# A change to a kernel

A Trainium2 kernel in raw Bass. Each change is traced through the code before it is run; then its result is given, and at the end why.

## The inputs

From the reference program:

~~~python
D_MODEL = 1024
BATCH = 1
SEQ = 256
DEPTH = 2
GRID_W = 64
CTX_LEN = 256
N_EVEN = (DEPTH + 1) // 2
N_ODD = DEPTH // 2
EPS = 1e-6
A_CH = D_MODEL // 2
CONV_K = 31
B_CH = D_MODEL // 2
B_HEADS = 8
B_HD = B_CH // B_HEADS
CHUNK = 128
IN_E = 2 * A_CH + 2 * B_CH
QK_NOPE = 128
QK_ROPE = 64
V_HD = 128
MLA_HEADS = D_MODEL // V_HD
Q_RANK = 384
KV_RANK = 256
IN_O = Q_RANK + KV_RANK + QK_ROPE
ROPE_AXIS = QK_ROPE // 2
ROPE_FREQS = ROPE_AXIS // 2
ROPE_BASE = 10000.0
Q_BLOCK = 128
ATTN_SCALE = (QK_NOPE + QK_ROPE) ** -0.5
D_FF = 2816
N_EXPERTS = 8
TOP_K = 2
D_EXPERT = 3584
DEPTH_2 = 1
HEAD_DIM = 64
ATTN_SCALE_2 = HEAD_DIM ** -0.5
SWA_HEADS = 8
SWA_KV_HEADS = 2
SWA_WINDOW = 128
SWA_Q = SWA_HEADS * HEAD_DIM
SWA_KV = SWA_KV_HEADS * HEAD_DIM
SSM_WIDTH = 512
SSM_GROUP = 16
SSM_GROUPS = SSM_WIDTH // SSM_GROUP
SSM_STATE = 64
DT_MIN = 0.001
DT_MAX = 0.1
MOBA_HEADS = 8
MOBA_KV_HEADS = 2
MOBA_BLOCK = 256
MOBA_TOPK = 3
MOBA_Q_CHUNK = 64
MOBA_Q = MOBA_HEADS * HEAD_DIM
def setup_inputs(seed=0):
    out = dict(first_inputs(seed))
    for name, value in second_inputs(seed + 1).items():
        if name != "x":
            out[name + "_2"] = value
    return out
def setup_inputs(seed=0):
    import zlib
    import numpy as np
    out = dict(_drawn_inputs(seed))
    spreads = {}
    factors = {'e_conv_b': 8.0,
     'e_ln_a_g': 7.093,
     'e_ln_a_b': 7.167,
     'e_ln_v_g': 8.0,
     'e_ln_v_b': 8.0,
     'e_b_s': 8.0,
     'o_g_q': 8.0,
     'o_g_kv': 8.0,
     'norm_mix_2': 5.911,
     'sinks_2': 77.425,
     'lam_re_2': 64.0,
     'lam_im_2': 37.52,
     'log_step_2': 39.384,
     'b_re_2': 52.28,
     'b_im_2': 53.024,
     'c_re_2': 52.872,
     'c_im_2': 51.68,
     'norm_ffn_2': 8.721,
     'norm_final_2': 22.541}
    for name, (base, spread) in spreads.items():
        noise = np.random.default_rng([zlib.crc32(name.encode()), seed]).standard_normal(out[name].shape)
        drawn = base * np.exp(spread * noise) if base else spread * noise
        out[name] = __import__('jax').numpy.asarray(drawn.astype(out[name].dtype))
    for name, factor in factors.items():
        out[name] = (out[name] * factor).astype(out[name].dtype)
    return out
~~~

## The kernel

This version passes the check below. Parts that the changes do not touch are left out, as marked.

~~~python
from contextlib import ExitStack
import numpy as np
import concourse.bass as bass
from concourse import mybir
F32 = mybir.dt.float32
F32R = mybir.dt.float32r
I32 = mybir.dt.int32
ALU = mybir.AluOpType
ACT = mybir.ActivationFunctionType
AX = mybir.AxisListType.X
P = 128
D = 1024
T = 256
KT = D // P
DEPTH = 2
EPS = 1e-6
# ... lines 17 to 22 left out
MLA_SCALE = (NOPE + ROPE) ** -0.5
D_FF = 2816
# ... lines 25 to 29 left out
N_HEAVY, N_LIGHT = 5, 3
SPARE = 4
N_ITEMS = N_EXPERTS + SPARE
PAIRS = 2
# ... lines 34 to 44 left out
N_ADA = 24
# ... lines 46 to 69 left out
ADA_FIRST = 4
COL_GROUPS = 4
Z_GROUPS = 16
TAPS_PER_GROUP = 6
def ada_after(m):
    first, last = (ADA_FIRST + max(0, (N_ADA - ADA_FIRST) * (n - 2) // (Z_GROUPS - 2)) for n in (m, m + 1))
# ... lines 76 to 101 left out
def half_used(half):
    return FU_UP + FU_DOWN * (half + 1) + SPLIT
# ... lines 104 to 114 left out
CONST_COLS, N_CONST = columns([("ident", P), ("tri", P), ("iota", P), ("iota8", 8), ("swa_dist", 384),
                               ("moba_dist", 384), ("rot", ROPE), ("cos", T), ("sin", T)])
PARAM_COLS, N_PARAM = columns([("c", 16), ("norm_g", 32), ("b_ada", 96), ("final_g", 8), ("norm_mix", 8),
                               ("norm_ffn", 8), ("norm_final", 8), ("conv_b", 4), ("ln_a_g", 4),
                               ("ln_a_b", 4), ("d_skip", 4), ("g_q", 3), ("g_kv", 2), ("conv_w", 4 * CONV_K),
                               ("lam_re", 16), ("lam_im", 16), ("log_step", 16), ("sinks", 8),
# ... lines 121 to 128 stand in the diff
    return sum(kt for kt, _, mod in NORMS[:n] if mod)
X_MIX0, X_FFN0, X_MIX1, X_MOE, X_MIX2, X_FFN2 = (KT * i for i in range(1, 7))
# ... lines 131 to 143 left out
def build(nc, A, out):
    with ExitStack() as ctx:
        def sb(name, *shape, dt=F32):
            return ctx.enter_context(nc.sbuf_tensor(name, list(shape), dt))
        def sem(name):
            return ctx.enter_context(nc.semaphore(name))
# ... lines 150 to 169 left out
        s_ada_cols = sem("ada_cols")
        s_mod_ready = sem("mod_ready")
# ... lines 172 to 177 stand in the diff
        s_z_ready = sem("z_ready")
        s_mh_hi = sem("mh_hi")
# ... lines 180 to 210 left out
        s_ffn_used = sem("ffn_used")
# ... lines 212 to 237 left out
        s_gap_exp = sem("gap_exp")
# ... lines 239 to 256 left out
        s_down_zero = sem("down_zero")
# ... lines 258 to 261 left out
        s_y_ready = sem("y_ready")
        s_y_added = sem("y_added")
        s_y_zero = sem("y_zero")
# ... lines 265 to 302 left out
        psum = ctx.enter_context(nc.psum_tensor("psum", [P, 8, 512], F32))
        def bank(b):
            return psum[:, b, :]
        def bank2(b):
            return psum[:, b, :].rearrange("p (s t) -> p s t", s=2)
        with nc.sbuf_tensor("ring", [P, RING, SLOT], F32) as ring:
            pass
        ring_r = sb("ring_r", P, RING, SLOT, dt=F32R)
        X = sb("X", P, 2, KT, T)
        with nc.sbuf_tensor("H", [P, 2, KT, T], F32) as H:
            pass
        H_lo = sb("H_lo", P, 2, KT, T, dt=F32R)
        const = sb("const", P, N_CONST)
        param = sb("param", P, N_PARAM)
        ones = sb("ones", P, P)
# ... lines 318 to 323 stand in the diff
        def ctx_half(t):
            return t[:, 1].rearrange("p k t -> p (k t)").rearrange("p (i c) -> p i c", i=SSM_TILES)
        def cn(name):
            a, b = CONST_COLS[name]
            return const[:, a:b]
        def pr(name):
            a, b = PARAM_COLS[name]
            return param[:, a:b]
        ident = cn("ident")
# ... lines 333 to 341 left out
        with nc.sbuf_tensor("region", [P, REGION], F32) as region:
            pass
        region_r = sb("region_r", P, REGION, dt=F32R)
        def reg(at, *shape):
            return placed(region, at, shape)
# ... lines 347 to 383 left out
        sq_ffn = reg(0, KT, 512)
# ... lines 385 to 394 left out
        v_tok = reg(14592, 4, D)
        o_T = reg(18688, KT, T)
        rot_t = reg(20736, KT, T)
        h_hi, h_lo = reg_r(0, 2, D), reg_r(2048, 2, D)
        x_hi, x_lo = reg_r(4096, KT, P), reg_r(5120, KT, P)
# ... lines 400 to 405 stand in the diff
        put = reg(22784, 2, P)
        pick = reg_r(23040, 2, P)
        y_T = reg(23296, KT, T)
# ... lines 409 to 415 left out
        rot_re, rot_im = ctx_half(X), ctx_half(H)
# ... lines 417 to 431 left out
        sq2 = reg(9728, KT, T)
# ... lines 433 to 446 left out
        logits, work8, eq8 = sm(48, 2, 8), sm(64, 2, 8), sm(80, 2, 8)
        first8, second8 = sm(96, 2, 8), sm(112, 2, 8)
        mask8, gate8, rank8 = sm(128, 2, 8), sm(144, 2, 8), sm(160, 2, 8)
        top1, top2, where1, gap, g1, g2 = (sm(176 + 2 * i, 2) for i in range(6))
# ... lines 451 to 463 left out
        def out_unit(q, memory=ring):
            half, n, kk = 1 - q // 4, (q % 4) // 2, q % 2
# ... lines 466 to 473 left out
        def _(sp):
            sp.dma_start(const[:, :], A["const"]).then_inc(s_small_in, 16)
            sp.dma_start(param[:, :], A["param"]).then_inc(s_small_in, 16)
            sp.dma_start(X[:, :, :, :], A["x"].rearrange("p (s k t) -> p s k t", s=2, k=KT)).then_inc(s_x_in, 16)
            def put_in(n, dst, src):
                sp.dma_start(dst, src).then_inc(w_in[n % RING], 16)
            def ada(n, layer, c):
                put_in(n, slot(n), cols(A["w_ada"][layer], c, 512))
            for n in range(N_ADA):
                if n == ADA_FIRST:
                    sp.wait_ge(s_norm_sum, 1)
# ... lines 485 to 513 left out
            for q in range(6):
                r0 = 1024 * (q % 3)
                r1 = min(r0 + 1024, D_FF)
# ... lines 517 to 557 left out
            n_light = sp.value_load(item_list[0:1, N_ITEMS:N_ITEMS + 1], min_val=1, max_val=1 + SPARE)
# ... lines 559 to 561 left out
            def put_in2(n, dst, src):
                sp.dma_start(dst, src).then_inc(w2_in[n % RING], 16)
            w_in_cols = {C2_A: 512, C2_B: 1024, C2_QA: 0, C2_QM: 1536}
            sp.wait_ge(s_x_updated, X_MIX1 + 1)
# ... lines 566 to 589 left out
            sp.wait_ge(s_h_ready, tiles_before(N_END2) + KT)
            sp.dma_start(out, H[:, 0, :, :].rearrange("p k t -> p (k t)")).then_inc(s_out_stored, 16)
            sp.wait_ge(s_out_stored, 16)
        @block.tensor
        def _(pe):
            def group(dst, pairs, arriving=None):
                for i, (lhsT, rhs) in enumerate(pairs):
                    if arriving is not None:
                        pe.wait_ge(s_h_ready, tiles_before(arriving) + i + 1)
                    mm = pe.matmul(dst, lhsT, rhs, start=(i == 0), stop=(i == len(pairs) - 1))
                return mm
            def product(out, parts, start, stop):
                for n, (a_hi, a_lo, b_hi, b_lo) in enumerate(parts):
                    first, last = start and n == 0, stop and n == len(parts) - 1
                    pe.matmul(out, a_hi, b_hi, start=first, stop=False)
# ... lines 605 to 607 left out
            def norm(n, squares):
                kt, sets, _ = NORMS[n]
# ... lines 610 to 618 stand in the diff
            pe.wait_ge(s_small_in, 32)
            pe.wait_ge(s_ones_ready, 1)
            norm(N_MIX0, sq)
# ... lines 622 to 640 left out
            pe.wait_ge(s_norm_std, 1)
# ... lines 642 to 646 left out
            for m in range(Z_GROUPS):
# ... lines 648 to 657 left out
                else:
# ... lines 659 to 663 left out
                    for k in range(KT):
                        if m == 0:
                            pe.wait_ge(s_h_ready, tiles_before(N_MIX0) + k + 1)
# ... lines 667 to 692 left out
            for q in range(8):
                half, n, kk = 1 - q // 4, (q % 4) // 2, q % 2
# ... lines 695 to 703 left out
                for i in range(4):
                    c = slice(i * P, (i + 1) * P)
                    for k in range(2):
                        at = 4 * half + 2 * kk + k
                        mm = product(bank(4 * n + i), [(w[:, k, c], v[:, k, c], cat_hi[:, at, :], cat_lo(at))],
                                     q in (0, 2) and k == 0, q in (5, 7) and k == 1)
                    if q in (5, 7):
# ... lines 711 to 719 stand in the diff
                    pe.wait_ge(s_ffn_free, 2 * c + i + 1)
                    for u in range(FU_PAIR):
                        pe.wait_ge(s_ffn_lo, 8 * c + FU_PAIR * i + u + 1)
                        if cs == 0 and i == 0:
                            pe.wait_ge(s_h_ready, tiles_before(N_FFN0) + 2 * u + 2)
                        w = [v[:, u, :].rearrange("p (k n) -> p k n", k=2) for v in (fw_hi, fw_lo)]
                        for k in range(2):
                            for m in range(2):
                                t = slice(P * m, P * m + P)
                                mm = product(bank2(b + m), [(w[0][:, k, t], w[1][:, k, t],
                                                             f_hi[:, :, 2 * u + k, :], f_lo[:, :, 2 * u + k, :])],
                                             u == 0 and k == 0, u == FU_PAIR - 1 and k == 1)
                        mm.then_inc(s_ffn_used, 1)
# ... lines 733 to 737 left out
            for half in range(2):
                pe.wait_ge(s_ffn_free, FT + 2 + half)
                for k in range(FT):
                    u = FU_UP + FU_DOWN * half + k
                    pe.wait_ge(s_ffn_lo, u + 1)
                    for i in range(4):
                        t = slice(P * i, P * i + P)
                        mm = product(bank(4 * (1 - half) + i), [(fw_hi[:, u % SPLIT, t], fw_lo[:, u % SPLIT, t],
# ... lines 746 to 752 stand in the diff
            for i in range(2):
                group(bank2(i), [(slot(n, KT, 320)[:, k, i * P:(i + 1) * P], H[:, :, k, :]) for k in range(KT)],
                      None if i else N_MIX1).then_inc(s_lat_ready, 1)
            group(bank2(2)[0:64], [(slot(n, KT, 320)[:, k, 256:320], H[:, :, k, :]) for k in range(KT)]
# ... lines 757 to 759 left out
            for i in range(3):
                group(bank(3 + i)[:, 0:T], [(slot(n, KT, Q_RANK)[:, k, i * P:(i + 1) * P], H[:, 0, k, :]) for k in range(KT)]
# ... lines 762 to 765 left out
            pe.matmul(psum[0:64, 2, 0:T], cn("rot")[0:64, :], k_pe[0:64, 0, :], start=True, stop=True).then_inc(s_rot_ready, 1)
# ... lines 767 to 843 left out
            pe.wait_ge(s_x_updated, X_MIX1)
            pe.sem_inc(s_quarter_used, SPLIT)
            norm(N_MOE, sq_moe)
            for t in range(2):
                mm = group(bank(0)[:, 8 * t:8 * t + 8], [(H[:, 0, k, t * P:(t + 1) * P],
                           pr("router").rearrange("p (k e) -> p k e", k=KT)[:, k, :]) for k in range(KT)],
                           None if t else N_MOE)
            mm.then_inc(s_logits_ready, 1)
            for i in range(4):
                for j in range(4):
                    t, k = divmod(4 * i + j, KT)
                    mm = pe.transpose(psum[:, 1 + i, j * P:(j + 1) * P], H[:, 0, k, t * P:(t + 1) * P], ident)
                mm.then_inc(s_htok_t, 1)
            pe.wait_ge(s_masks_ready, 1)
# ... lines 858 to 863 stand in the diff
                    for j in range(4):
                        k = 4 * b + j
                        mm = group(psum[:, b, j * P:(j + 1) * P],
# ... lines 867 to 872 stand in the diff
            def expert(it, light=None):
# ... lines 874 to 892 left out
                def scatter():
                    pe.wait_ge(s_ye_sb, 2 * it + 2)
                    for b in range(4):
# ... lines 896 to 898 left out
                        mm.then_inc(s_y_ready, 1)
# ... lines 900 to 902 left out
                for q in range(QUARTERS):
                    b = q % SPLIT
                    pe.wait_ge(s_split_lo, QUARTERS * it + q + 1)
                    if q < UP_QUARTERS:
# ... lines 907 to 915 left out
                        for i in range(2):
                            if j < WIDE_UPS:
                                k, to, first, last = 4 * part + q % 4, 2 * mat + i, True, True
                            else:
                                k, to, first, last = 2 * (q % 4) + i, 2 * mat, i == 0, i == 1
# ... lines 921 to 940 left out
                        gather(it + 1)
# ... lines 942 to 951 stand in the diff
            with pe.Fori(2 * PAIRS, PAIRS + N_HEAVY) as it:
                expert(it)
            pe.wait_ge(s_items_ready, 2)
            n_light = pe.value_load(item_list[0:1, N_ITEMS:N_ITEMS + 1], min_val=1, max_val=1 + SPARE)
            with pe.Fori(0, n_light) as i:
                expert(i + PAIRS + N_HEAVY, i + PAIRS)
            pe.wait_ge(s_ye_sb, 2 * (n_light + PAIRS + N_HEAVY) + 2)
            pe.wait_ge(s_put_sb, n_light + PAIRS + N_HEAVY)
            for b in range(4):
                for j in range(2):
# ... lines 962 to 970 stand in the diff
                    pe.wait_ge(w2_in[n % RING], 16 * (n // RING + 1))
                if t == 1:
                    pe.wait_ge(s_norm_std, N_MIX2 + 1)
# ... lines 974 to 976 left out
                if kind == "feat":
                    mm = group(b[:, 0:T], [(w[:, k, c:c + P], H[:, 0, k, :]) for k in range(KT)])
                elif kind == "dup":
                    for half in range(2):
# ... lines 981 to 1089 left out
            pe.wait_ge(s_x_updated, X_MIX2)
# ... lines 1091 to 1114 left out
            pe.wait_ge(s_norm_std, N_FFN2 + 1)
# ... lines 1116 to 1127 left out
            pe.wait_ge(s_x_updated, X_FFN2)
# ... lines 1129 to 1132 left out
        def down_unit(half, k):
            return slot(CH_DOWN + 3 * half + k // 8)[:, k % 8, :]
# ... lines 1135 to 1137 left out
        def ff2_unit(d, k):
            return slot(C2_FF2 + d, 4, D)[:, k, :]
        def norm_place(n):
# ... lines 1141 to 1157 stand in the diff
                for k in range(kt):
                    act.wait_ge(s_norm_scaled, modulated_before(n) + k + 1)
                    for s in range(sets):
                        a = act.activation(H[:, s, k, :], H[:, s, k, :], ACT.Identity, bias=mod[:, layer, at + k, s:s + 1])
                    a.then_inc(s_h_ready, 1)
            def updated(base):
                return lambda k: act.wait_ge(s_x_updated, base + k + 1)
# ... lines 1165 to 1169 left out
            act.activation(silu_c[:, :, 0:2], pr("c").rearrange("p (k s) -> p k s", k=KT), ACT.Silu).then_inc(s_silu_c, 1)
            act.activation(scr[:, 0, :], pr("log_step"), ACT.Exp).then_inc(s_ssm_theta, 1)
# ... lines 1172 to 1175 left out
            act.activation(scr[:, 3, :], scr[:, 2, :], ACT.Sin, scale=0.5).then_inc(s_ssm_sin, 1)
            norm(N_MIX0, X, sq, lambda k: act.wait_ge(s_x_in, 16), D)
# ... lines 1178 to 1199 left out
            for m in range(Z_GROUPS):
                i, part = z_group(m)
                if part == 0:
                    act.wait_ge(s_z_ready, m + 1)
                    act.activation(gated(i), bank2(2 * (i % 2)), ACT.Sigmoid).then_inc(s_sig_ready, 1)
# ... lines 1205 to 1215 left out
                if m == Z_GROUPS - 2:
                    act.wait_ge(s_v_var, 1)
                    act.activation(v_rs, v_mv[:, :, 1], ACT.Sqrt, bias=EPS).then_inc(s_v_std, 1)
                    act.wait_ge(s_lna_sum, 1)
                    act.activation(rstd[:, 1, :], bank(LNA_BANK), ACT.Copy, scale=1.0 / 512).then_inc(s_lna_mean, 1)
# ... lines 1221 to 1226 left out
            for i in range(4):
                act.wait_ge(s_lna_centered, i + 1)
                act.activation(lna_sq[:, i, :], conv_out[:, i, :], ACT.Square).then_inc(s_lna_sq, 1)
# ... lines 1230 to 1235 left out
            act.activation(rstd[:, 0, :], bank(LNA_BANK), ACT.Sqrt, bias=EPS, scale=1.0 / 512).then_inc(s_lna_std, 1)
            for i in range(4):
                act.wait_ge(s_lna_scaled, i + 1)
                act.activation(conv_out[:, i, :], conv_out[:, i, :], ACT.Silu, bias=pr("ln_a_b")[:, i:i + 1],
                               scale=pr("ln_a_g")[:, i:i + 1])
# ... lines 1241 to 1245 left out
            def ffn_hi(c, cs, u):
                act.wait_ge(s_ffn_used, 8 * c + u + 1)
# ... lines 1248 to 1254 left out
            for k in range(KT):
                act.wait_ge(s_norm_scaled, modulated_before(N_FFN0) + k + 1)
# ... lines 1257 to 1259 left out
            def ffn_silu(p, ps):
                act.wait_ge(s_ffn_used, pair_used(p))
# ... lines 1262 to 1275 left out
            for half in range(2):
                for k in range(FT):
                    u = FU_UP + FU_DOWN * half + k
                    n = CH_DOWN + 3 * half + k // 8
                    if k % 8 == 0:
                        act.wait_ge(w_in[n % RING], landed(n))
                    act.wait_ge(s_ffn_used, u + 1)
                    act.wait_ge(s_ffn_free, k + 1 + 3)
                    act.activation(g_hi[:, u % SPLIT, :], ffn_h[:, k, :], ACT.Copy)
# ... lines 1285 to 1291 stand in the diff
                dst = kv_lat[:, :, i, :] if i < 2 else k_pe[0:64, :, :]
                act.activation(dst, bank2(i) if i < 2 else bank2(2)[0:64], ACT.Copy).then_inc(s_lat_sb, 1)
# ... lines 1294 to 1296 left out
            norm(N_KV, kv_lat, sq, turned_over, KV_RANK)
            norm(N_Q, q_lat, sq, turned_over, Q_RANK)
            for h in range(MLA_HEADS):
                act.wait_ge(s_kn_ready, h + 1)
                act.activation(k_n[:, h, :, :], bank2(h % 4), ACT.Copy).then_inc(s_kn_sb, 1)
# ... lines 1302 to 1306 left out
            for u in range(UNITS + 3):
                if u < UNITS:
# ... lines 1309 to 1311 left out
                    act.activation(probs[:, u % 3, :], bank(u % 3), ACT.Exp, bias=neg_max[:, u % 4:u % 4 + 1],
                                   scale=MLA_SCALE, accum_out=row_sum[:, u % 4:u % 4 + 1]).then_inc(s_exp_ready, 1)
# ... lines 1314 to 1330 left out
            act.activation(g2, gap, ACT.Exp).then_inc(s_gap_exp, 1)
# ... lines 1332 to 1375 left out
            act.wait_ge(s_down_zero, 1)
            with act.Fori(0, PAIRS) as i:
                expert(2 * i)
                expert(2 * i + 1, i)
            with act.Fori(2 * PAIRS, PAIRS + N_HEAVY) as it:
                expert(it)
            act.wait_ge(s_items_ready, 2)
            n_light = act.value_load(item_list[0:1, N_ITEMS:N_ITEMS + 1], min_val=1, max_val=1 + SPARE)
            with act.Fori(0, n_light) as i:
# ... lines 1385 to 1392 stand in the diff
                act.wait_ge(s_proj_ready, t + 1)
                src = bank(6 + t % 2)[:, 0:T]
                if kind == "tok":
                    a = act.activation(places[name].rearrange("p a b -> p (a b)"), src, ACT.Copy)
                else:
                    a = act.activation(places[name][:, i, :], src, ACT.Sigmoid if name == "gate" else ACT.Copy)
                a.then_inc(s_proj_sb, 1)
            def soft(a):
                act.wait_ge(s_am_ready, a + 1)
                for i, (lo, hi) in enumerate(((0, P), (P, 384))):
                    x = act.activation(p2[:, a % 2, lo:hi], p2[:, a % 2, lo:hi], ACT.Exp, bias=a_neg[:, a % 2, i:i + 1],
                                       scale=SCALE2, accum_out=a_sum[:, a % 2, i:i + 1])
# ... lines 1405 to 1456 left out
            for k in range(KT):
                act.wait_ge(s_h_ready, tiles_before(N_FFN2) + k + 1)
                act.activation(n_hi[:, k, :], H[:, 0, k, :], ACT.Copy).then_inc(s_n_hi_ready, 1)
# ... lines 1460 to 1489 left out
        def _(dve):
            def norm(n, src, dst, g, signal):
                kt, sets, _ = NORMS[n]
                dve.wait_ge(s_norm_std, n + 1)
                r = rstd[:, n % 2, 0:sets * T]
                dve.reciprocal(r, r)
                dve.drain()
                for k in range(kt):
                    for s in range(sets):
# ... lines 1499 to 1504 stand in the diff
            def column(name):
                return lambda k, s: pr(name)[:, k:k + 1]
            def add_gated(dst_tile, ready, count, b, layer, at, sets):
                dve.wait_ge(ready, count)
                for s in range(sets):
                    x = X[:, s, dst_tile, :]
                    i = dve.scalar_tensor_tensor(x, bank2(b)[:, s, :], mod[:, layer, at + dst_tile, s:s + 1], x, ALU.mult, ALU.add)
                i.then_inc(s_x_updated, 1)
            def modulation(layer, first, last, gains, turned):
# ... lines 1514 to 1516 left out
                dve.tensor_tensor(mod[:, layer, first:last, :],
                                  psum[:, 7, at + 2 * first:at + 2 * last].rearrange("p (v s) -> p v s", s=2),
                                  b.unsqueeze(2).broadcast_to([P, last - first, 2]), ALU.add).then_inc(s_mod_ready, 1)
# ... lines 1520 to 1527 left out
            dve.memset(ones[:, :], 1.0).then_inc(s_ones_ready, 1)
# ... lines 1529 to 1582 left out
            for k in range(KT):
# ... lines 1584 to 1587 left out
                x.then_inc(s_h_ready, 1)
# ... lines 1589 to 1607 left out
            for m in range(Z_GROUPS - 2):
                if m < 8 and m % 2:
# ... lines 1610 to 1612 left out
                    dve.tensor_tensor(gated(i), bank2(2 * (i % 2) + 1), gated(i), ALU.mult).then_inc(s_a_ready, 1)
# ... lines 1614 to 1641 left out
            for i in range(4):
                dve.tensor_tensor(conv_out[:, i, :], conv_out[:, i, :], rstd[:, 1, :], ALU.subtract).then_inc(s_lna_centered, 1)
# ... lines 1644 to 1663 left out
            dve.reciprocal(rstd[:, 0, :], rstd[:, 0, :])
            dve.drain()
            for i in range(4):
                dve.tensor_tensor(conv_out[:, i, :], conv_out[:, i, :], rstd[:, 0, :], ALU.mult).then_inc(s_lna_scaled, 1)
# ... lines 1668 to 1670 left out
                                  ).then_inc(s_cat_ready, 1)
            for q in range(4, 8):
# ... lines 1673 to 1678 stand in the diff
                dve.tensor_tensor(lo, up_unit(cs, u), hi.bitcast(F32), ALU.subtract).then_inc(s_ffn_lo, 1)
            ffn_lo(0, 0, 0)
            ffn_lo(0, 0, 1)
            modulated(N_FFN0)
            for k in range(KT):
                dve.wait_ge(s_ffn_h_hi, k + 1)
                for s in range(2):
                    x = dve.scalar_tensor_tensor(f_lo[:, s, k, :], H[:, s, k, :], mod[:, 0, 24 + k, s:s + 1],
                                                 f_hi[:, s, k, :].bitcast(F32), ALU.add, ALU.subtract)
                x.then_inc(s_h_ready, 1)
# ... lines 1689 to 1702 left out
            for half in range(2):
                for k in range(FT):
                    u = FU_UP + FU_DOWN * half + k
                    dve.wait_ge(s_ffn_hi, u + 1)
                    dve.tensor_tensor(g_lo[:, u % SPLIT, :], ffn_h[:, k, :], g_hi[:, u % SPLIT, :].bitcast(F32), ALU.subtract)
                    dve.tensor_tensor(fw_lo[:, u % SPLIT, :], down_unit(half, k), fw_hi[:, u % SPLIT, :].bitcast(F32),
# ... lines 1709 to 1716 stand in the diff
            cos, sin = cn("cos")[0:64, :], cn("sin")[0:64, :]
            dve.wait_ge(s_rot_ready, 1)
# ... lines 1719 to 1733 left out
            for u in range(UNITS + 1):
# ... lines 1735 to 1740 left out
                if u:
# ... lines 1742 to 1744 left out
                    dve.reciprocal(row_sum[:, c], row_sum[:, c])
                    dve.drain()
# ... lines 1747 to 1752 stand in the diff
                return col.unsqueeze(2).broadcast_to([P, 2, 8])
            def choose(values, top, chosen):
                dve.tensor_reduce(top, values, AX, ALU.max)
                dve.drain()
                dve.tensor_tensor(eq8, values, wide(top), ALU.is_equal)
# ... lines 1758 to 1764 left out
                dve.tensor_tensor(chosen, iota8, wide(where1), ALU.is_equal)
# ... lines 1766 to 1769 left out
            choose(logits, top1, first8)
            dve.scalar_tensor_tensor(work8, first8, -1e30, logits, ALU.mult, ALU.add)
            dve.drain()
            choose(work8, top2, second8)
            dve.tensor_tensor(mask8, first8, second8, ALU.add)
# ... lines 1775 to 1791 stand in the diff
                dve.tensor_tensor(h_lo[:, i // 2, v], bank(1 + i), h_hi[:, i // 2, v].bitcast(F32), ALU.subtract).then_inc(s_htok_sb, 1)
            dve.wait_ge(s_rank_ready, 1)
            dve.tensor_copy(rank8, bank(5)[:, 0:16].rearrange("p (t e) -> p t e", t=2))
# ... lines 1795 to 1797 left out
            dve.tensor_tensor(fold, ident[:, 0:LIGHT_CAP], ident[:, LIGHT_CAP:P], ALU.add)
# ... lines 1799 to 1809 stand in the diff
                    for half, r in enumerate((rank, rank2)):
                        c = slice(LIGHT_CAP * half, LIGHT_CAP * half + LIGHT_CAP)
                        dve.tensor_scalar(pick[:, t, c], cn("iota")[:, 0:LIGHT_CAP], r, m, ALU.is_equal, ALU.mult)
                        x = dve.tensor_scalar(put[:, t, c], cn("iota")[:, 0:LIGHT_CAP], r, g, ALU.is_equal, ALU.mult)
# ... lines 1814 to 1855 left out
            for table, own in ((item_rank, rank8), (item_mask, mask8), (item_gate, gate8)):
# ... lines 1857 to 1860 left out
                              off4.unsqueeze(1).broadcast_to([P, 2, SPARE]), ALU.subtract)
# ... lines 1862 to 1867 stand in the diff
                    k = slice(4 * b, 4 * b + 4)
# ... lines 1869 to 1871 left out
            def add_y(it, b):
                y = y_T[:, 2 * b:2 * b + 2, :]
                if b == 0:
                    dve.wait_ge(s_y_ready, 4 * it + 4)
                dve.tensor_tensor(y, y, bank2(2 + b), ALU.add).then_inc(s_y_added, 1)
# ... lines 1877 to 1918 left out
            dve.wait_ge(s_down_zero, 1)
            with dve.Fori(0, PAIRS) as i:
                expert(2 * i)
                expert(2 * i + 1, i)
            with dve.Fori(2 * PAIRS, PAIRS + N_HEAVY) as it:
                expert(it)
            dve.wait_ge(s_items_ready, 2)
# ... lines 1926 to 1941 stand in the diff
            def turns(tab, r, chunks):
# ... lines 1943 to 1946 left out
            def state_drive(r):
                er, ei = turns(rot_re, r, True), turns(rot_im, r, True)
                xr, xi = by_chunk(bank2(4)), by_chunk(bank2(5))
# ... lines 1950 to 2044 left out
            def add_bank(i, ready, count):
                dve.wait_ge(ready, count)
# ... lines 2047 to 2052 stand in the diff
                dve.tensor_tensor(lo, ff1_unit(cs, u), hi.bitcast(F32), ALU.subtract).then_inc(s_ff_lo, 1)
            ff1_lo(0, 0, 0)
            norm(N_FFN2, X, H, column("norm_ffn"), s_h_ready)
            for k in range(KT):
                dve.wait_ge(s_n_hi_ready, k + 1)
                dve.tensor_tensor(n_lo[:, k, :], H[:, 0, k, :], n_hi[:, k, :].bitcast(F32), ALU.subtract).then_inc(s_n_lo_ready, 1)
# ... lines 2059 to 2088 left out
        def _(pool):
# ... lines 2090 to 2112 left out
            pool.wait_ge(s_x_updated, X_MIX1)
            pool.memset(y_T, 0.0).then_inc(s_y_zero, 1)
            pool.wait_ge(s_x_updated, X_MOE)
# ... lines 2116 to 2145 left out
def constants():
    f = np.float32
    out = np.zeros((P, N_CONST), f)
    def put(name, v):
# ... lines 2150 to 2182 left out
            "norm_mix": tiles(v["norm_mix_2"]), "norm_ffn": tiles(v["norm_ffn_2"]), "norm_final": tiles(v["norm_final_2"]),
# ... lines 2184 to 2214 left out
~~~

## The check

Each version is built for the chip and then run in the instruction-level simulator with its race detector on. The run must end, and the outputs must be finite and agree with the reference within bounds. A version can fail by a data race, a semaphore race, a deadlock, NaN or inf, wrong values, a read of memory that it has not written, or a refusal by the build. The simulator fills memory that was never written with NaN and refuses most reads of bytes that still belong to an earlier tile.

## Change 1, to the kernel above

~~~diff
--- before.py
+++ after.py
@@ -121,8 +121,10 @@
                                ("router", KT * N_EXPERTS)])
 FAR = 1e33
 NORMS = [(KT, 2, True), (KT, 2, True), (KT, 2, True), (2, 2, False), (3, 1, False), (KT, 1, True),
-         (KT, 1, False), (KT, 1, False), (KT, 1, False), (KT, 1, False)]
-(N_MIX0, N_FFN0, N_MIX1, N_KV, N_Q, N_MOE, N_END1, N_MIX2, N_FFN2, N_END2) = range(10)
+         (KT, 2, False), (KT, 1, False), (KT, 1, False)]
+(N_MIX0, N_FFN0, N_MIX1, N_KV, N_Q, N_MOE, N_MIX2, N_FFN2, N_END2) = range(9)
+NORM_BANK = {N_FFN0: 0}
+FOLDED = {N_FFN0: (4, 1), N_MIX1: (4, 2), N_MOE: (KT - 1, 3), N_FFN2: (KT - 1, 4)}
 def tiles_before(n):
     return sum(kt for kt, _, _ in NORMS[:n])
 def modulated_before(n):
@@ -172,6 +174,9 @@
         s_norm_sq = sem("norm_sq")
         s_norm_sum = sem("norm_sum")
         s_norm_std = sem("norm_std")
+        s_folded = sem("folded")
+        s_var12 = sem("var12")
+        s_put_first = sem("put_first")
         s_norm_scaled = sem("norm_scaled")
         s_h_ready = sem("h_ready")
         s_x_updated = sem("x_updated")
@@ -318,6 +323,7 @@
         mod = sb("mod", P, DEPTH, 48, 2)
         gain = sb("gain", P, 4, KT, 2)
         rstd = sb("rstd", P, 2, 512)
+        gain12 = sb("gain12", P, KT)
         silu_c = sb("silu_c", P, KT, 32)
         ada_sel = sb("ada_sel", P, 2)
         small = sb("small", P, 400)
@@ -400,6 +406,7 @@
         he_hi, he_lo = reg_r(6144, ET, P), reg_r(9728, ET, P)
         w_hi, w_lo = reg_r(13312, SPLIT, QUARTER), reg_r(17408, SPLIT, QUARTER)
         sq_moe = reg(6144, KT, T)
+        sq_both = reg(6144, KT, 2 * T)
         e_h = reg(21504, 2, 512)
         ye = rstd.rearrange("p a b -> p (a b)")
         putT = reg(22528, T)
@@ -610,9 +617,12 @@
                 w = sets * T
                 if n:
                     pe.wait_ge(s_norm_std, n)
-                for k in range(kt):
+                together, count = FOLDED.get(n, (1, 0))
+                if count:
+                    pe.wait_ge(s_folded, count)
+                for k in [0] + list(range(together, kt)):
                     pe.wait_ge(s_norm_sq, tiles_before(n) + k + 1)
-                    mm = pe.matmul(bank(7)[:, 0:w], ones[:, :], squares[:, k, 0:w], start=(k == 0), stop=(k == kt - 1))
+                    mm = pe.matmul(bank(NORM_BANK.get(n, 7))[:, 0:w], ones[:, :], squares[:, k, 0:w], start=(k == 0), stop=(k == kt - 1))
                 mm.then_inc(s_norm_sum, 1)
             def h_tiles(n):
                 pe.wait_ge(s_h_ready, tiles_before(n) + NORMS[n][0])
@@ -711,9 +721,8 @@
                         mm.then_inc(s_mix_ready, 1)
                 if q < 4:
                     mm.then_inc(s_out_used, 1)
-            pe.wait_ge(s_x_updated, X_MIX0)
+            norm(N_FFN0, sq_ffn)
             pe.sem_inc(s_ffn_used, SPLIT)
-            norm(N_FFN0, sq_ffn)
             def ffn_up(c, cs):
                 for i in range(2):
                     b = 2 * ((2 * cs + i) % 3)
@@ -746,7 +755,6 @@
                                                                  g_hi[:, u % SPLIT, :], g_lo[:, u % SPLIT, :])],
                                      k == 0, k == FT - 1)
                     mm.then_inc(s_ffn_used, 1)
-            pe.wait_ge(s_x_updated, X_FFN0)
             norm(N_MIX1, sq_ffn)
             n = CH_KV
             pe.wait_ge(w_in[n % RING], landed(n))
@@ -858,6 +866,10 @@
             group(bank(5)[:, 0:8], [(cn("tri"), mask8[:, 0, :])])
             group(bank(5)[:, 8:16], [(cn("tri"), mask8[:, 1, :]), (ones[:, :], mask8[:, 0, :])])
             group(bank(5)[:, 16:24], [(ones[:, :], mask8[:, 0, :]), (ones[:, :], mask8[:, 1, :])]).then_inc(s_rank_ready, 1)
+            pe.wait_ge(s_y_zero, 1)
+            for b in range(2):
+                mm = pe.matmul(bank(6 + b), ones[:, :], y_T[:, 0:2, :].rearrange("p k t -> p (k t)"), start=True, stop=True)
+            mm.then_inc(s_down_zero, 1)
             def gather(it):
                 pe.wait_ge(s_select_ready, it + 1)
                 for b in range(2):
@@ -867,6 +879,7 @@
                                    [(h[:, t, k * P:(k + 1) * P], pick[:, t, :]) for t in range(2) for h in (h_hi, h_lo)])
                     mm.then_inc(s_gather_ready, 1)
             def turn_put():
+                pe.wait_ge(s_put_first, 1)
                 for t in range(2):
                     mm = pe.transpose(psum[:, 6, t * P:(t + 1) * P], put[:, t, :], ident)
                 mm.then_inc(s_put_turned, 1)
@@ -942,10 +955,6 @@
             pe.wait_ge(s_items_ready, 1)
             pe.wait_ge(s_htok_sb, 4)
             gather(0)
-            pe.wait_ge(s_y_zero, 1)
-            for b in range(2):
-                mm = pe.matmul(bank(6 + b), ones[:, :], y_T[:, 0:2, :].rearrange("p k t -> p (k t)"), start=True, stop=True)
-            mm.then_inc(s_down_zero, 1)
             with pe.Fori(0, PAIRS) as i:
                 expert(2 * i)
                 expert(2 * i + 1, i)
@@ -962,9 +971,7 @@
                     i = 2 * b + j
                     mm = pe.matmul(psum[:, 2 + b, j * T:(j + 1) * T], ye[:, i * P:(i + 1) * P], putT, start=True, stop=True)
                 mm.then_inc(s_y_ready, 1)
-            pe.wait_ge(s_x_updated, X_MOE)
-            norm(N_END1, sq_moe)
-            norm(N_MIX2, sq_moe)
+            norm(N_MIX2, sq_both)
             def project(t):
                 n, kind, c, _ = PROJ[t]
                 if t in (ci[0] for ci in CHUNK_ITEMS):
@@ -1141,17 +1148,21 @@
             return {N_MIX0: (0, 0), N_FFN0: (0, 24), N_MIX1: (1, 0), N_MOE: (1, 24)}[n]
         @block.scalar
         def _(act):
-            def norm(n, src, squares, ready, dim, meanwhile=None):
+            def square(n, src, squares, ready, k):
+                sets = NORMS[n][1]
+                ready(k)
+                act.activation(squares[:, k, 0:sets * T].rearrange("p (s t) -> p s t", s=sets), src[:, 0:sets, k, :], ACT.Square
+                               ).then_inc(s_norm_sq, 1)
+            def norm(n, src, squares, ready, dim, meanwhile=None, first=0):
                 kt, sets, _ = NORMS[n]
                 w = sets * T
-                for k in range(kt):
-                    ready(k)
-                    act.activation(squares[:, k, 0:w].rearrange("p (s t) -> p s t", s=sets), src[:, 0:sets, k, :], ACT.Square
-                                   ).then_inc(s_norm_sq, 1)
+                for k in range(first, kt):
+                    square(n, src, squares, ready, k)
                 if meanwhile:
                     meanwhile()
                 act.wait_ge(s_norm_sum, n + 1)
-                act.activation(rstd[:, n % 2, 0:w], bank(7)[:, 0:w], ACT.Sqrt, bias=EPS, scale=1.0 / dim).then_inc(s_norm_std, 1)
+                act.activation(rstd[:, n % 2, 0:w], bank(NORM_BANK.get(n, 7))[:, 0:w], ACT.Sqrt, bias=EPS, scale=1.0 / dim
+                               ).then_inc(s_norm_std, 1)
             def shift(n):
                 kt, sets, _ = NORMS[n]
                 layer, at = norm_place(n)
@@ -1285,7 +1296,9 @@
                     act.activation(fw_hi[:, u % SPLIT, :], down_unit(half, k), ACT.Copy).then_inc(s_ffn_hi, 1)
                     if not half and k == 1:
                         ffn_silu(FT - 1, FT - 1)
-            norm(N_MIX1, X, sq_ffn, updated(X_MIX0), D)
+                    if half and 7 <= k < 11:
+                        square(N_MIX1, X, sq_ffn, updated(X_MIX0), k - 7)
+            norm(N_MIX1, X, sq_ffn, updated(X_MIX0), D, first=4)
             shift(N_MIX1)
             for i in range(3):
                 act.wait_ge(s_lat_ready, i + 1)
@@ -1385,8 +1398,14 @@
                 expert(i + PAIRS + N_HEAVY, i + PAIRS)
             act.wait_ge(s_quarter_used, QUARTERS * (n_light + PAIRS + N_HEAVY) + SPLIT)
             act.activation(ye[:, 0:512], bank(6), ACT.Copy).then_inc(s_ye_sb, 1)
-            norm(N_END1, X, sq_moe, updated(X_MIX1), D)
-            norm(N_MIX2, X, sq_moe, lambda k: act.wait_ge(s_h_ready, tiles_before(N_END1) + k + 1), D)
+            for k in range(KT):
+                act.wait_ge(s_x_updated, X_MIX1 + k + 1)
+                act.activation(sq_both[:, k, 0:T], X[:, 0, k, :], ACT.Square)
+                act.activation(sq_both[:, k, T:2 * T], X[:, 0, k, :], ACT.Square, scale=pr("final_g")[:, k:k + 1]).then_inc(s_norm_sq, 1)
+            act.wait_ge(s_norm_sum, N_MIX2 + 1)
+            act.activation(rstd[:, 1, 0:T], bank(7)[:, 0:T], ACT.Sqrt, bias=EPS, scale=1.0 / D)
+            act.wait_ge(s_var12, 1)
+            act.activation(rstd[:, 0, 0:T], rstd[:, 0, 0:T], ACT.Sqrt).then_inc(s_norm_std, 1)
             places = {"ka": ka, "va": va, "u": u_T, "qa": qa, "qm": qm, "km": km, "vm": vm, "gate": gates}
             def take(t):
                 _, kind, _, (name, i) = PROJ[t]
@@ -1499,6 +1518,14 @@
                         i = dve.scalar_tensor_tensor(dst[:, s, k, :], src[:, s, k, :], g(k, s), r[:, s * T:(s + 1) * T],
                                                      ALU.mult, ALU.mult)
                     i.then_inc(signal, 1)
+            def fold_squares(n, squares, k):
+                dve.wait_ge(s_norm_sq, tiles_before(n) + k + 1)
+                w = NORMS[n][1] * T
+                together, count = FOLDED[n]
+                dve.drain()
+                x = dve.tensor_tensor(squares[:, 0, 0:w], squares[:, 0, 0:w], squares[:, k, 0:w], ALU.add)
+                if k == together - 1:
+                    x.then_inc(s_folded, 1)
             def modulated(n):
                 layer, at = norm_place(n)
                 norm(n, X, H, lambda k, s: gain[:, 2 * layer + at // 24, k, s:s + 1], s_norm_scaled)
@@ -1673,6 +1700,9 @@
                 out_weights_lo(q)
             for i in range(KT):
                 add_gated(i, s_mix_ready, i + 1, i, 0, 16, 2)
+                if i == 3:
+                    for k in range(1, 4):
+                        fold_squares(N_FFN0, sq_ffn, k)
             def ffn_lo(c, cs, u):
                 dve.wait_ge(s_ffn_hi, 8 * c + u + 1)
                 hi, lo = (v[:, u % SPLIT, :].rearrange("p (k w n) -> p k w n", k=2, w=2) for v in (fw_hi, fw_lo))
@@ -1709,8 +1739,12 @@
                                       ALU.subtract).then_inc(s_ffn_lo, 1)
                     if not half and k == 1:
                         ffn_product(FT - 1, FT - 1)
-            for i in range(KT):
-                add_gated(i, s_ffn_used, half_used(i // 4), (i + 4) % 8, 0, 40, 2)
+                    if half and 5 <= k < 9:
+                        add_gated(k - 5, s_ffn_used, half_used(0), k - 1, 0, 40, 2)
+                    if half and 11 <= k < 14:
+                        fold_squares(N_MIX1, sq_ffn, k - 10)
+            for i in range(4, KT):
+                add_gated(i, s_ffn_used, half_used(1), i - 4, 0, 40, 2)
             modulated(N_MIX1)
             norm(N_KV, kv_lat, kv_lat, column("g_kv"), s_h_ready)
             norm(N_Q, q_lat, q_lat, column("g_q"), s_h_ready)
@@ -1747,6 +1781,8 @@
                     dve.tensor_scalar(probs[:, v % 3, :], probs[:, v % 3, :], row_sum[:, c], None, ALU.mult).then_inc(s_p_ready, 1)
             for i in range(KT):
                 add_gated(i, s_wo_ready, i + 1, i, 1, 16, 1)
+                if 0 < i < KT - 1:
+                    fold_squares(N_MOE, sq_moe, i)
             modulated(N_MOE)
             iota8 = cn("iota8").unsqueeze(1).broadcast_to([P, 2, 8])
             def wide(col):
@@ -1775,17 +1811,6 @@
             dve.tensor_tensor(gap, top2, top1, ALU.subtract).then_inc(s_gap_ready, 1)
             dve.drain()
             dve.sem_inc(s_masks_ready, 1)
-            dve.wait_ge(s_gap_exp, 1)
-            dve.tensor_scalar(g1, g2, 1.0, None, ALU.add)
-            dve.drain()
-            dve.reciprocal(g1, g1)
-            dve.drain()
-            dve.tensor_tensor(g2, g2, g1, ALU.mult)
-            dve.drain()
-            dve.tensor_tensor(gate8, first8, wide(g1), ALU.mult)
-            dve.tensor_tensor(work8, second8, wide(g2), ALU.mult)
-            dve.drain()
-            dve.tensor_tensor(gate8, gate8, work8, ALU.add)
             for i in range(4):
                 v = slice(512 * (i % 2), 512 * (i % 2) + 512)
                 dve.wait_ge(s_htok_hi, i + 1)
@@ -1799,11 +1824,24 @@
             dve.wait_ge(s_e_ready, 1)
             dve.drain()
             for t in range(2):
-                rank, m, g = (v[:, t, 0:1] for v in (rank8, mask8, gate8))
-                dve.tensor_scalar(pick[:, t, :], cn("iota"), rank, m, ALU.is_equal, ALU.mult)
-                x = dve.tensor_scalar(put[:, t, :], cn("iota"), rank, g, ALU.is_equal, ALU.mult)
+                x = dve.tensor_scalar(pick[:, t, :], cn("iota"), rank8[:, t, 0:1], mask8[:, t, 0:1], ALU.is_equal, ALU.mult)
             x.then_inc(s_select_ready, 1)
             dve.sem_inc(s_items_ready, 1)
+            dve.wait_ge(s_gap_exp, 1)
+            dve.tensor_scalar(g1, g2, 1.0, None, ALU.add)
+            dve.drain()
+            dve.reciprocal(g1, g1)
+            dve.drain()
+            dve.tensor_tensor(g2, g2, g1, ALU.mult)
+            dve.drain()
+            dve.tensor_tensor(gate8, first8, wide(g1), ALU.mult)
+            dve.tensor_tensor(work8, second8, wide(g2), ALU.mult)
+            dve.drain()
+            dve.tensor_tensor(gate8, gate8, work8, ALU.add)
+            dve.drain()
+            for t in range(2):
+                x = dve.tensor_scalar(put[:, t, :], cn("iota"), rank8[:, t, 0:1], gate8[:, t, 0:1], ALU.is_equal, ALU.mult)
+            x.then_inc(s_put_first, 1)
             def select(it):
                 for t in range(2):
                     rank, rank2, m, g = (v[:, t, bass.ds(it, 1)] for v in (item_rank, item_rank2, item_mask, item_gate))
@@ -1862,6 +1900,7 @@
             dve.drain()
             dve.tensor_tensor(item_rank2, item_rank, heavy_off.unsqueeze(1).broadcast_to([P, 2, N_ITEMS + 1]), ALU.subtract)
             dve.tensor_scalar(sink8, pr("sinks"), 1.0 / SCALE2, None, ALU.mult)
+            dve.tensor_tensor(gain12[:, :], pr("final_g"), pr("norm_mix"), ALU.mult)
             dve.drain()
             def tokens_lo(it):
                 for b in range(2):
@@ -1926,16 +1965,35 @@
             n_light = dve.value_load(item_list[0:1, N_ITEMS:N_ITEMS + 1], min_val=1, max_val=1 + SPARE)
             with dve.Fori(0, n_light) as i:
                 expert(i + PAIRS + N_HEAVY, i + PAIRS)
+            def add_expert(i, y):
+                x = X[:, 0, i, :]
+                return dve.scalar_tensor_tensor(x, y, mod[:, 1, 40 + i, 0:1], x, ALU.mult, ALU.add)
+            dve.drain()
+            for i in range(2):
+                add_expert(i, y_T[:, i, :])
             dve.wait_ge(s_quarter_used, QUARTERS * (n_light + PAIRS + N_HEAVY) + SPLIT)
             dve.tensor_copy(ye[:, 512:1024], bank(7)).then_inc(s_ye_sb, 1)
+            for i in range(2, KT):
+                add_expert(i, y_T[:, i, :])
+            dve.drain()
             for b in range(4):
-                add_y(n_light + PAIRS + N_HEAVY, b)
-            dve.drain()
-            for i in range(KT):
-                x = X[:, 0, i, :]
-                dve.scalar_tensor_tensor(x, y_T[:, i, :], mod[:, 1, 40 + i, 0:1], x, ALU.mult, ALU.add).then_inc(s_x_updated, 1)
-            norm(N_END1, X, X, column("final_g"), s_h_ready)
-            norm(N_MIX2, X, H, column("norm_mix"), s_h_ready)
+                dve.wait_ge(s_y_ready, 4 * (n_light + PAIRS + N_HEAVY) + b + 1)
+                for i in range(2):
+                    add_expert(2 * b + i, bank2(2 + b)[:, i, :]).then_inc(s_x_updated, 1)
+            dve.wait_ge(s_norm_sum, N_MIX2 + 1)
+            r12, r1 = rstd[:, 0, 0:T], rstd[:, 1, 0:T]
+            dve.tensor_scalar(r12, bank(7)[:, 0:T], EPS / D, EPS * EPS, ALU.mult, ALU.add)
+            dve.drain()
+            dve.scalar_tensor_tensor(r12, bank(7)[:, T:2 * T], 1.0 / D, r12, ALU.mult, ALU.add).then_inc(s_var12, 1)
+            dve.wait_ge(s_norm_std, N_MIX2 + 1)
+            dve.reciprocal(r12, r12)
+            dve.drain()
+            for k in range(KT):
+                dve.scalar_tensor_tensor(H[:, 0, k, :], X[:, 0, k, :], gain12[:, k:k + 1], r12, ALU.mult, ALU.mult).then_inc(s_h_ready, 1)
+            dve.reciprocal(r1, r1)
+            dve.drain()
+            for k in range(KT):
+                dve.scalar_tensor_tensor(X[:, 0, k, :], X[:, 0, k, :], pr("final_g")[:, k:k + 1], r1, ALU.mult, ALU.mult)
             for j in range(4):
                 x = dve.tensor_scalar(diag_d[:, j, :], ident, pr("d_skip")[:, j:j + 1], None, ALU.mult)
             x.then_inc(s_diag_ready, 1)
@@ -2047,6 +2105,8 @@
                 dve.tensor_tensor(X[:, 0, i, :], X[:, 0, i, :], bank(i)[:, 0:T], ALU.add).then_inc(s_x_updated, 1)
             for i in range(KT):
                 add_bank(i, s_wout_ready, i + 1)
+                if 0 < i < KT - 1:
+                    fold_squares(N_FFN2, sq2, i)
             def ff1_lo(c, cs, u):
                 dve.wait_ge(s_ff_hi, 4 * c + u + 1)
                 hi, lo = (v[:, u, :].rearrange("p (k n) -> p k n", k=4) for v in (f2_hi, f2_lo))
~~~

### Trace

1. Hunks in order.
 - Tables: N_END1 goes, N_MIX2 becomes (KT, 2), NORM_BANK sends N_FFN0 to bank 0, FOLDED lists four norms.
 - Semaphores s_folded, s_var12, s_put_first; SBUF gain12 (32 bytes per partition); view sq_both at 6144..10240.
 - PE norm: skips folded tiles and waits on s_folded. Two s_x_updated waits go and the s_ffn_used credit moves after the norm.
 - PE: the zero matmul into banks 6 and 7 moves up; turn_put waits on s_put_first; one norm(N_MIX2, sq_both) replaces two.
 - ACT: `square` split out; four N_MIX1 squares move into the down loop; the N_MIX2 tail is rewritten.
 - DVE: fold_squares, earlier add_gated, later gate chain, gain12, a new final sum and a joint norm.

2. s_folded has one producer, DVE. The increments come at k == together-1: k=3 for N_FFN0 (1), k=3 for N_MIX1 (2), k=6 for N_MOE (3), k=6 for N_FFN2 (4). The loops run k = 1..3, 1..3, 1..6, 1..6, so each reaches its last. PE then multiplies tiles 0,4,5,6,7 or 0,7, with start at 0 and stop at 7. Each fold has `dve.drain()` before it, so the running sum in tile 0 is not read stale. Counts agree.

3. Can N_FFN0 in bank 0 meet a reader? add_gated(0) read bank 0 before the fold that increments s_folded, and PE waits for that. The first ffn_up also uses bank 0 (cs=0, i=0), but waits on s_h_ready `tiles_before(N_FFN0) + 2`, which follows ACT's Sqrt of bank 0. Closed. The removed X_MIX0 wait is covered: the eighth square needs the eighth X update, and norm waits for that square. The later s_ffn_used credit depends only on squares that ACT issues before `meanwhile`, so no cycle forms.

4. Down loop, half 1. DVE at k=5 waits for half_used(0), which is all of half 0 on PE; its operands were made earlier. It adds tile 0 from bank 4, then tiles 1..3 from banks 5..7 at k=6..8. Half 1 writes banks 0..3, so there is no bank clash. ACT at k=7 needs the tile 0 update, made after DVE's k=5 work; ACT at k=10 needs tile 3, made at DVE's k=8. DVE at k=11 folds tile 1, squared at ACT k=8. Each dependence points backward in k. N_MIX1's PE norm writes bank 7, whose reader add_gated(3) precedes the fold. Whether sq_ffn (0..4096) overlaps live g or ffn_h cannot be settled, because those placements are left out.

5. Tiles 4..7 of N_MIX1 read banks 0..3 after half_used(1), with s_x_updated values 21..24, and ACT squares them with first=4. The following groups into banks 0 and 1 wait on s_h_ready for N_MIX1. The removed X_FFN0 wait closes here.

6. Zero matmul: PE waits on s_y_zero, so Pool has written y_T. DVE changes y_T only after s_down_zero. Bank 7 was last used by N_MOE's norm, read before the H tiles that the logits needed. The gathers use banks 0 and 1. Lines 921 to 941 are left out, and no printed use of 6 or 7 runs between the old and new places.

7. Gate chain: pick for item 0 needs rank8 and mask8 only. put needs gate8, drained after the add, and s_put_first holds the transpose until put is written. g2 comes from ACT through s_gap_exp. Later select(it) calls follow on the same queue, with `dve.drain()` calls between. Closed, apart from hidden lines 1795 to 1797.

8. Final expert sum: DVE drains, adds y_T to tiles 0..7 of X, drains again, then adds banks 2..5. For N items, s_y_ready reaches 4N+b+1 after bank 2+b, and PE fills the next bank meanwhile, a different one. X_MIX1=24, so s_x_updated runs 25..32 in tile order, as ACT waits. sq_both overlays he_hi and part of he_lo, finished by then because the final y matmuls follow. Sum and order hold.

9. Joint formula: with m1 = mean(x²) and m2 = mean((g x)²), the two norms multiply to x·g·g'/sqrt(m2 + EPS·m1 + EPS²). DVE forms bank·EPS/D + EPS², plus the second half/D. This agrees. gain12 is written before the drain that precedes tokens_lo. The counts s_norm_sum=7 and s_norm_std=7 match N_MIX2=6 plus one, and s_h_ready gains 8 as tiles_before says.

10. Bank 7 after that matmul. ACT: `act.wait_ge(s_norm_sum, N_MIX2 + 1)` then `act.activation(rstd[:, 1, 0:T], bank(7)[:, 0:T], ACT.Sqrt, ...)`. DVE: `dve.wait_ge(s_norm_sum, N_MIX2 + 1)` then `dve.tensor_scalar(r12, bank(7)[:, 0:T], ...)` and a second read of columns 256..511. Is anything between the two engines? s_var12 is incremented after both DVE reads and awaited after ACT's read, so it orders neither pair. Both engines are released by the same increment, and both read all 128 partitions of bank 7. The Trainium skill's PSUM page says two engines on one bank and quadrant collide, ScalarE-read with VectorE-read included, and that colliding readers mostly get wrong data. No printed line keeps them apart.

11. Remaining order in that tail: r1 is written by ACT before the Sqrt that increments s_norm_std, so DVE's reciprocal of it is ordered. The project group with t=1, in bank 7, waits on s_norm_std, after every read. N_FFN2's fold over sq2 resembles N_MOE's and closes the same way by count.

12. Weighing: counts, folds, arithmetic and the moved waits hold. One place stands open: ACT and DVE reading bank 7 together, released by one semaphore on every schedule. Bytes themselves would be unharmed if only writes were checked, so a pass remains possible, but a bank conflict is the likeliest first report.

Verdict before the run: it fails with a data race (chance of passing: 45 in 100).

### Result

The version failed with a data race.

~~~text
PsumBankConflict: PSUM bank conflict (core 0): Activation READ(psum) and the earlier DVE READ(psum) both use PSUM bank 7, partitions 0-31, and nothing orders them: the earlier instruction is DVE instruction #1795 and engine Activation is only synchronized with DVE instructions through #1794.
Prior Instruction I-16448 : DVE TensorScalarPtr wait:S[norm_sum]>=7 out=[dt.float32@rstd_set:[[1024, 128], [1, 256]]] in=[dt.float32@psum_set+3584:[[4096, 128], [1, 256]], 0.0000000009765625, 0.000000000001] op0=AluOpType.mult reverse0=False op1=AluOpType.add reverse1=False apply_transpose=False is_tensor_scalar_addr=False is_scalar_tensor_tensor=False is_tensor_tensor_scan=False negate_second_output=False 
Current Instruction I-12498 : ACT Activation wait:S[norm_sum]>=7 out=[dt.float32@rstd_set+512:[[1024, 128], [1, 256]]] in=[dt.float32@psum_set+3584:[[4096, 128], [1, 256]], 0.000001, 0.0009765625, 0] func=ActivationFunctionType.Sqrt 
~~~

## Trying a fix

Step 10 found this fault. The message's Activation is ACT's Sqrt of `bank(7)[:, 0:T]` into `rstd[:, 1, 0:T]`, and DVE instruction #1795 is the `tensor_scalar` into `r12`. Both wait only for `norm_sum` at 7. ACT must wait for both DVE reads before its own.

~~~diff
--- before.py
+++ after.py
@@ -1404,6 +1404,6 @@
                 act.activation(sq_both[:, k, T:2 * T], X[:, 0, k, :], ACT.Square, scale=pr("final_g")[:, k:k + 1]).then_inc(s_norm_sq, 1)
             act.wait_ge(s_norm_sum, N_MIX2 + 1)
+            act.wait_ge(s_var12, 1)
             act.activation(rstd[:, 1, 0:T], bank(7)[:, 0:T], ACT.Sqrt, bias=EPS, scale=1.0 / D)
-            act.wait_ge(s_var12, 1)
             act.activation(rstd[:, 0, 0:T], rstd[:, 0, 0:T], ACT.Sqrt).then_inc(s_norm_std, 1)
             places = {"ka": ka, "va": va, "u": u_T, "qa": qa, "qm": qm, "km": km, "vm": vm, "gate": gates}
~~~

DVE increments `s_var12` on its second read of bank 7, behind the first, so the moved wait puts ACT's read after both. DVE needs nothing from ACT between `s_norm_sum` and that increment, so no cycle forms, and no count changes. `s_norm_std` still follows both ACT writes and holds PE's `t == 1` projection off bank 7. The first fault may hide others: the wider `sq_both` against left-out Pool work after X_MOE, or a later tail hazard. A pass is the likelier end. Chance of passing: 82 in 100.

The patched version passed the check.

The pass confirms that the moved wait ends the conflict, in the simulator; the patched version was not run on a chip. It is a cure: `s_var12` puts DVE's two reads before ACT's. It gives up ACT's `Sqrt` running beside DVE's sum, and ACT's `s_norm_sum` wait is now redundant. The forecast's possible second fault did not show. No run tested the other hunks alone. The try's "ACT must wait for both DVE reads" is stricter than the rule: either order would do, and a semaphore on ACT's read that DVE awaits before its own reads would also order the pairs.

## Why change 1 failed

Two engines on one PSUM bank and quadrant need an order between them, reads against reads included. The rule comes from the check's message and the Trainium skill's PSUM page, which measured error 1004 and mostly wrong data for overlapping ScalarE and VectorE reads, so a chip would be harmed whenever the two overlap. Before change 1 ACT alone read the norm's sum in bank 7; DVE worked on `rstd` after `s_norm_std`.

The trace in hindsight. The forecast before the run was right, and step 10 decided it.

False steps:
- Step 1, "Two s_x_updated waits go": PE loses three, `X_MIX0`, `X_FFN0` and `X_MOE`.
- Step 3, "depends only on squares": PE's norm also waits on `s_folded` (1, from DVE) and `s_norm_std` (1).
- Step 5, "s_x_updated values 21..24": `updated(X_MIX0)` with `X_MIX0` = 8 and k = 4..7 gives 13..16.
- Step 6, "Lines 921 to 941 are left out": the gap ends at 940, since line 941, `gather(it + 1)`, is printed.
- Step 12, "Bytes themselves would be unharmed": the PSUM page says colliding readers mostly get wrong data.

Steps 4, 6 and 7 rested partly on left-out lines. The patched version keeps those hunks and passed, so the check raised no objection to their placement or counts.

To carry over. When a change gives a second engine a read or a write in a PSUM bank and quadrant that another engine uses, check that a semaphore orders the two accesses; a shared wait on the producing matmul does not order two readers.
